# A change to a kernel

A Trainium2 kernel in Tile. Each change is traced through the code before it is run; then its result is given, and at the end why.

## The inputs

From the reference program:

~~~python
D_MODEL = 1024
BATCH = 1
SEQ = 2048
DEPTH = 2
HEAD_DIM = 64
N_HEADS = D_MODEL // HEAD_DIM
MEM_LEN = 256
MEM_HEADS = 4
SB_HEADS = (N_HEADS - MEM_HEADS) // 2
DIFF_HEADS = (N_HEADS - MEM_HEADS) // 2
DIFF_QK_DIM = HEAD_DIM // 2
DIFF_V_DIM = 2 * DIFF_QK_DIM
SWA_Q_HEADS = N_HEADS - MEM_HEADS
SWA_KV_HEADS = SWA_Q_HEADS // 4
SWA_GROUP = SWA_Q_HEADS // SWA_KV_HEADS
WINDOW = 128
BLOCK = 128
ROPE_THETA = 500000.0
ROPE_FRACTION = 4
MIX_WIDTH = N_HEADS * HEAD_DIM
DEEPNORM_ALPHA = (2 * DEPTH) ** 0.25
DEEPNORM_BETA = (8 * DEPTH) ** -0.25
LN_EPS = 1e-5
NEG_BIG = -1e30
N_EVEN = (DEPTH + 1) // 2
N_ODD = DEPTH // 2
EVEN_WIDTHS = (SB_HEADS * HEAD_DIM, SB_HEADS * HEAD_DIM, SB_HEADS * HEAD_DIM,
               DIFF_HEADS * 2 * DIFF_QK_DIM, DIFF_HEADS * 2 * DIFF_QK_DIM, DIFF_HEADS * DIFF_V_DIM,
               MEM_HEADS * HEAD_DIM, MIX_WIDTH)
EVEN_VALUE_SLOTS = (2, 5)
ODD_VALUE_SLOTS = (2,)
EVEN_IN = sum(EVEN_WIDTHS)
ODD_IN = sum(ODD_WIDTHS)
def setup_inputs(seed: int = 0) -> dict:
    key = jax.random.key(seed)
    ks = jax.random.split(key, 16)
    def nrm(k, shape, std):
        return std * jax.random.normal(k, shape, jnp.float32)
    fan = D_MODEL ** -0.5
    x = nrm(ks[0], (BATCH, SEQ, D_MODEL), 1.0)
    mem = nrm(ks[1], (BATCH, MEM_LEN, D_MODEL), 1.0)
    offsets = jax.random.randint(ks[2], (BATCH, 1), 0, 4096, dtype=jnp.int32)
    positions = offsets + jnp.arange(SEQ, dtype=jnp.int32)[None, :]
    memkv_scale = jnp.concatenate([jnp.ones((MEM_HEADS * HEAD_DIM,), jnp.float32),
                                   jnp.full((MEM_HEADS * HEAD_DIM,), DEEPNORM_BETA, jnp.float32)])
    out_std = MIX_WIDTH ** -0.5 * DEEPNORM_BETA
    return {
        'x': x,
        'mem': mem,
        'positions': positions,
        'w_in_even': nrm(ks[3], (N_EVEN, D_MODEL, EVEN_IN), fan) * _col_scale(EVEN_WIDTHS, EVEN_VALUE_SLOTS),
        'w_memkv_even': nrm(ks[4], (N_EVEN, D_MODEL, 2 * MEM_HEADS * HEAD_DIM), fan) * memkv_scale,
        'diff_lambda_even': nrm(ks[5], (N_EVEN, 4, DIFF_QK_DIM), 0.1),
        'diff_subln_even': 1.0 + nrm(ks[6], (N_EVEN, DIFF_V_DIM), 0.02),
        'w_out_even': nrm(ks[7], (N_EVEN, MIX_WIDTH, D_MODEL), out_std),
        'ln_g_even': 1.0 + nrm(ks[8], (N_EVEN, D_MODEL), 0.02),
        'ln_b_even': nrm(ks[9], (N_EVEN, D_MODEL), 0.02),
        'w_in_odd': nrm(ks[10], (N_ODD, D_MODEL, ODD_IN), fan) * _col_scale(ODD_WIDTHS, ODD_VALUE_SLOTS),
        'w_memkv_odd': nrm(ks[11], (N_ODD, D_MODEL, 2 * MEM_HEADS * HEAD_DIM), fan) * memkv_scale,
        'sinks_odd': nrm(ks[12], (N_ODD, SWA_Q_HEADS), 0.5),
        'w_out_odd': nrm(ks[13], (N_ODD, MIX_WIDTH, D_MODEL), out_std),
        'ln_g_odd': 1.0 + nrm(ks[14], (N_ODD, D_MODEL), 0.02),
        'ln_b_odd': nrm(ks[15], (N_ODD, D_MODEL), 0.02),
    }
def setup_inputs(seed=0):
    import zlib
    import numpy as np
    out = dict(_drawn_inputs(seed))
    spreads = {}
    factors = {'mem': 7.758,
     'w_memkv_even': 8.0,
     'diff_lambda_even': 8.0,
     'diff_subln_even': 8.0,
     'ln_g_even': 3.0,
     'ln_b_even': 2.848,
     'w_memkv_odd': 8.0,
     'sinks_odd': 64.0,
     'w_out_odd': 3.693,
     'ln_g_odd': 8.247,
     'ln_b_odd': 8.228}
    for name, (base, spread) in spreads.items():
        noise = np.random.default_rng([zlib.crc32(name.encode()), seed]).standard_normal(out[name].shape)
        drawn = base * np.exp(spread * noise) if base else spread * noise
        out[name] = jnp.asarray(drawn.astype(out[name].dtype))
    for name, factor in factors.items():
        out[name] = (out[name] * factor).astype(out[name].dtype)
    return out
~~~

## The kernel

This version passes the check below. Parts that the changes do not touch are left out, as marked.

~~~python
import math
from contextlib import ExitStack, contextmanager
import concourse.bass as bass
import concourse.tile as tile
from concourse import mybir
F32 = mybir.dt.float32
F32R = mybir.dt.float32r
BF16 = mybir.dt.bfloat16
I32 = mybir.dt.int32
AF = mybir.ActivationFunctionType
ALU = mybir.AluOpType
AX = mybir.AxisListType
S = 2048
D = 1024
P = 128
NB = S // P
TC = 512
NT = S // TC
NEG = -1e30
ALPHA = 4.0 ** 0.25
EPS = 1e-5
LAMBDA_INIT = 0.8 - 0.6 * math.exp(-0.3 * 0)
TWO_PI = 2.0 * math.pi
# ... lines 24 to 26 left out
MAGIC = 12582912.0
MIX = "VP"
EVAC_C = "AAAV"
FILL = 0.95
SHUF_D = [4, 5, 6, 7, 0, 1, 2, 3] + list(range(8, 32))
SHUF_S = [8, 9, 10, 11, 12, 13, 14, 15, 0, 1, 2, 3, 4, 5, 6, 7] + list(range(16, 32))
class Net:
    def __init__(self, ctx, tc, ins, out):
        self.tc = tc
        self.nc = tc.nc
        self.i = ins
        self.out = out
        self.sb = ctx.enter_context(tc.tile_pool(name="sb", bufs=1))
        self.dr = ctx.enter_context(tc.tile_pool(name="dr", bufs=1, space=bass.MemoryType.DRAM))
        self.n = 0
        self.turns = {}
    def nm(self, base):
        self.n += 1
        return f"{base}_{self.n}"
    @contextmanager
    def phase(self, bufs, banks):
        old = getattr(self, "state", None)
        with ExitStack() as ctx:
            pool = ctx.enter_context(self.tc.tile_pool(name=self.nm("ph"), bufs=1, reuse_waits="tile"))
            ps = ctx.enter_context(self.tc.tile_pool(name=self.nm("pp"), bufs=1, space=bass.MemoryType.PSUM, reuse_waits="tile"))
            self.state = ({**(old[0] if old else {}), **{k: (n, pool) for k, n in bufs.items()}}, {k: (n, ps) for k, n in banks.items()})
            yield
        self.state = old
    def t(self, tag, dt=F32, shape=None):
        width = {"big": 2048, "wo": 1024, "row": 2048, "xr": 2048, "ks": 2048, "ex": 2048,  "w": 1024, "w2": 2048, "rx": 1024, "gb": 1024, "kv": 2048, "cs": 1024, "vg": 1024}.get(tag, 512)
        n, pool = self.state[0][tag]
        return pool.tile([P, width] if shape is None else shape, dt, tag=tag, bufs=n, name=self.nm(tag))
    def psum(self, tag, shape=None):
        n, pool = self.state[1][tag]
        return pool.tile([P, 512] if shape is None else shape, F32, tag=tag, bufs=n, name=self.nm("ps" + tag))
    def tiny(self, w=8, dt=F32, tag="tiny", bufs=12):
        return self.sb.tile([P, w], dt, tag=tag, bufs=bufs, name=self.nm(tag))
    def dma(self, out, in_):
        out, in_ = (x.bitcast(F32) if x.dtype == F32R else x for x in (out, in_))
        self.nc.sync.dma_start(out, in_)
    def turn(self, key, pattern):
        k = self.turns.get(key, 0)
        self.turns[key] = k + 1
        return pattern[k % len(pattern)]
    def evac(self, out, in_, pattern="AV"):
        if self.turn(pattern, pattern) == "A":
            self.nc.scalar.copy(out, in_)
        else:
            self.nc.vector.tensor_copy(out, in_)
    def consts(self):
        nc, sb = self.nc, self.sb
        self.ident = sb.tile([P, P], F32, name="ident")
        self.dma(self.ident, self.i["consts"][0])
        self.identb = sb.tile([P, P], BF16, name="identb")
        nc.vector.tensor_copy(self.identb, self.ident)
        self.m_strict = sb.tile([P, P], BF16, name="m_strict")
        self.m_band = sb.tile([P, 2 * P], BF16, name="m_band")
        for k, dst in ((1, self.m_strict), (2, self.m_band[:, :P]), (3, self.m_band[:, P:])):
            t = self.t("c2")
            self.dma(t[:, :P], self.i["consts"][k])
            nc.vector.tensor_copy(dst, t[:, :P])
        self.m_causal = self.m_band[:, P:]
        self.freq = sb.tile([P, 2], F32, name="freq")
        self.dma(self.freq, self.i["freq"])
        self.halfpi = sb.tile([P, 1], F32, name="halfpi")
        nc.vector.memset(self.halfpi, math.pi / 2)
        self.zero = sb.tile([P, 1], F32, name="zero")
        nc.vector.memset(self.zero, 0.0)
        self.fold = sb.tile([P, 64], F32, name="fold")
        nc.vector.tensor_copy(self.fold, self.ident[:, :64])
        nc.vector.tensor_add(self.fold, self.fold, self.ident[:, 64:])
        self.mhalf = sb.tile([P, 8], F32, name="mhalf")
        nc.vector.memset(self.mhalf, -0.5)
        dl = self.t("c2")
        self.dma(dl[:, :128], self.i["dl"].partition_broadcast(P))
        pr = self.t("c2")[:, :64]
        dlv = dl[:, :128].rearrange("p (a b c) -> p a b c", a=2, b=2)
        nc.vector.tensor_mul(pr.rearrange("p (a c) -> p a c", a=2), dlv[:, :, 0, :], dlv[:, :, 1, :])
        sm = self.tiny(2)
        nc.vector.reduce_sum(sm, pr.rearrange("p (a c) -> p a c", a=2), axis=AX.X)
        ex = self.tiny(2)
        nc.scalar.activation(ex, sm, AF.Exp)
        self.nlam = sb.tile([P, 1], F32, name="nlam")
        nc.vector.tensor_sub(self.nlam, ex[:, 1:2], ex[:, 0:1])
        nc.vector.tensor_scalar_add(self.nlam, self.nlam, -LAMBDA_INIT)
        self.subg = sb.tile([P, 1], F32, name="subg")
        sg = self.tiny(1)
        for k in range(2):
            self.dma(sg[64 * k:64 * k + 64], self.i["subln"])
        nc.vector.tensor_scalar_mul(self.subg, sg, 1.0 - LAMBDA_INIT)
        self.sink = sb.tile([1, 12], F32, name="sink")
        self.dma(self.sink, self.i["sinks"].unsqueeze(0))
        self.ones = sb.tile([1, P], F32, name="ones")
        nc.vector.memset(self.ones, 1.0)
    def rope_tables(self, k, sink):
        nc = self.nc
        for t in range(NT):
            posi = self.t("c2", I32)
            self.dma(posi, self.i["pos"][t * TC:(t + 1) * TC].partition_broadcast(P))
            ang = self.t("c2")
            nc.vector.tensor_copy(ang, posi)
# ... lines 128 to 135 left out
            sink(t, n, ang)
    def wtile(self, src):
        nc = self.nc
        raw = self.t("w")
        self.dma(raw, src)
        hi = self.t("w", F32R)
        lo = self.t("w", F32R)
        nc.scalar.copy(hi, raw)
        nc.gpsimd.tensor_sub(lo, raw, hi.bitcast(F32))
        return (hi.rearrange("p (c f) -> p c f", c=8), lo.rearrange("p (c f) -> p c f", c=8))
    def split(self, raw, tag):
        nc = self.nc
        hi, lo = self.t(tag, F32R), self.t(tag, F32R)
        nc.scalar.copy(hi, raw)
        nc.vector.tensor_sub(lo, raw, hi.bitcast(F32))
        return hi, lo
    def load_x(self):
        self.xs = []
        for t in range(NT):
            row = []
            for h in range(2):
                raw = self.t("xr")
                self.dma(raw, self.i["xT"][t, h])
                row.append(self.split(raw, "big"))
            self.xs.append(row)
    def xpart(self, t, c, k, sl=slice(0, 512)):
        v = self.xs[t][c // 4][k].rearrange("p (c t) -> p c t", c=4)
        return v[:, c % 4, sl]
    def proj_t(self, w, t):
        ps = self.psum("mm")
        k = 0
        for c in range(8):
            for a, b in ((0, 0), (0, 1), (1, 0)):
                self.nc.tensor.matmul(ps, w[a][:, c, :], self.xpart(t, c, b), start=(k == 0), stop=(k == 23))
                k += 1
        return ps
    def spill_parts(self, ps, dst, t, scale=None):
        nc = self.nc
        hi = self.t("c2", F32R)
        lo = self.t("c2", F32R)
        if scale is None:
            nc.scalar.copy(hi, ps)
            nc.vector.tensor_sub(lo, ps, hi.bitcast(F32))
        else:
            nc.scalar.mul(hi, ps, scale)
            nc.vector.scalar_tensor_tensor(lo, ps, scale, hi.bitcast(F32), ALU.mult, ALU.subtract)
        self.dma(dst[0, :, t * TC:(t + 1) * TC], hi)
        self.dma(dst[1, :, t * TC:(t + 1) * TC], lo)
    def rope(self, ps, cs, sn, shuf, t):
        nc = self.nc
        sl = slice(t * TC, (t + 1) * TC)
        q = self.t("c2")
        nc.scalar.copy(q, ps)
        sw = self.t("c2")
        nc.vector.stream_shuffle(sw, q, shuf)
        nc.gpsimd.tensor_mul(q, q, cs[:, sl])
        nc.vector.tensor_mul(sw, sw, sn[:, sl])
        nc.vector.tensor_add(q, q, sw)
        return q
    def layer1_proj(self):
        nc, dr = self.nc, self.dr
        W = self.i["we"]
        self.load_x()
        self.rope2 = dr.tile([2, P, S], F32, name="rope2")
        self.sbq = [dr.tile([2, P, S], F32R, name=f"sbq{p}") for p in range(3)]
        self.sbk = [dr.tile([2, P, S], F32R, name=f"sbk{p}") for p in range(3)]
        self.dfq = [dr.tile([2, P, S], F32R, name=f"dfq{p}") for p in range(3)]
        self.dfk = [dr.tile([2, P, S], F32R, name=f"dfk{p}") for p in range(3)]
        self.om = dr.tile([2, P, S], F32, name="om")
        self.v1 = dr.tile([NB, P, 768], F32, name="v1")
        self.silu = [dr.tile([P, S], F32, name=f"silu{f}") for f in range(6)]
        self.m1 = dr.tile([8, P, S], F32, name="m1")
        side = self.memory()
        for p in range(3):
            for base, dst in ((0, self.sbq), (3, self.sbk)):
                w = self.wtile(W[base + p])
                for t in range(NT):
                    self.spill_parts(self.proj_t(w, t), dst[p], t)
                    if p or base:
                        next(side, None)
                        next(side, None)
        for _ in side:
            pass
        for g in range(3):
            self.values(g)
        cd, sd = self.t("xr"), self.t("xr")
        def sink_d(t, ab, ang):
            nc.scalar.activation(sd[:, t * TC:(t + 1) * TC], ang, AF.Sin)
            nc.scalar.activation(cd[:, t * TC:(t + 1) * TC], ab, AF.Sin, bias=self.halfpi, scale=-1.0)
        def sink_s(t, ab, ang):
            nc.scalar.activation(ang, ang, AF.Sin)
            nc.scalar.activation(ab, ab, AF.Sin, bias=self.halfpi, scale=-1.0)
            self.dma(self.rope2[0, :, t * TC:(t + 1) * TC], ab)
            self.dma(self.rope2[1, :, t * TC:(t + 1) * TC], ang)
        self.rope_tables(0, sink_d)
        self.rope_tables(1, sink_s)
        for p in range(3):
            for base, dst in ((9, self.dfq), (12, self.dfk)):
                w = self.wtile(W[base + p])
                for t in range(NT):
                    r = self.rope(self.proj_t(w, t), cd, sd, SHUF_D, t)
                    hi = self.t("c2", F32R)
                    lo = self.t("c2", F32R)
                    nc.scalar.copy(hi, r)
                    nc.gpsimd.tensor_sub(lo, r, hi.bitcast(F32))
                    self.dma(dst[p][0, :, t * TC:(t + 1) * TC], hi)
                    self.dma(dst[p][1, :, t * TC:(t + 1) * TC], lo)
        self.gates(W[20:28], self.silu, self.om, self.m1,
                   [(f, t) for f in range(6) for t in range(NT)] + [(f, t) for t in range(NT) for f in (6, 7)])
    def values(self, g):
        nc = self.nc
        wv = (self.t("xr", F32R, [P, 8, 256]), self.t("xr", F32R, [P, 8, 256]))
        for c in range(0, 8, 4):
            raw = self.t("w", F32, [P, 4, 256])
            self.dma(raw, self.i["wv"][g, :, c:c + 4, :])
            nc.scalar.copy(wv[0][:, c:c + 4, :], raw)
            nc.gpsimd.tensor_sub(wv[1][:, c:c + 4, :], raw, wv[0][:, c:c + 4, :].bitcast(F32))
        for b in range(NB):
            ps = self.psum("mm")
            k = 0
            for c in range(8):
                for x_, w_ in ((0, 0), (0, 1), (1, 0)):
                    lhs = self.xpart(b // 4, c, x_, slice((b % 4) * P, (b % 4 + 1) * P))
                    nc.tensor.matmul(ps[:, :256], lhs, wv[w_][:, c, :], start=(k == 0), stop=(k == 23))
                    k += 1
            v = self.t("c2")
            self.evac(v[:, :256], ps[:, :256])
            self.dma(self.v1[b, :, 256 * g:256 * g + 256], v[:, :256])
    def dup_parts(self, hi, lo, src, hh):
        nc = self.nc
        me, ot = slice(64 * hh, 64 * hh + 64), slice(64 - 64 * hh, 128 - 64 * hh)
        nc.scalar.copy(hi[me], src[me])
        nc.vector.tensor_sub(lo[me], src[me], hi[me].bitcast(F32))
        nc.scalar.copy(hi[ot], hi[me].bitcast(F32))
        nc.vector.tensor_copy(lo[ot], lo[me].bitcast(F32))
    def load_mem(self):
        raw = self.t("xr")
        self.dma(raw, self.i["memT"])
        return [x.rearrange("p (c t) -> p c t", c=8) for x in self.split(raw, "xr")]
    def memkv(self, W, parts):
        nc = self.nc
        mk = self.t("w2", F32R, [P, 4, 2, 256])
        mv = self.t("mv", F32, [P, 2, 256])
        for f in range(2):
            w = self.wtile(W[f])
            ps = self.psum("mm")
            k = 0
            for c in range(8):
                for a, b in ((0, 0), (0, 1), (1, 0)):
                    nc.tensor.matmul(ps[:, :256], w[a][:, c, :], parts[b][:, c, :], start=(k == 0), stop=(k == 23))
                    k += 1
            for hh in range(2):
                self.dup_parts(mk[:, 2 * f + hh, 0, :], mk[:, 2 * f + hh, 1, :], ps[:, :256], hh)
            yield
        for f in range(2):
            w = self.wtile(W[2 + f])
            for b in range(2):
                ps = self.psum("mm")
                k = 0
                for c in range(8):
                    for a, x_ in ((0, 0), (0, 1), (1, 0)):
                        nc.tensor.matmul(ps[:, :P], parts[x_][:, c, b * P:(b + 1) * P], w[a][:, c, :], start=(k == 0), stop=(k == 23))
                        k += 1
                nc.vector.tensor_copy(mv[:, b, f * P:(f + 1) * P], ps[:, :P])
            yield
        self.mkv = mk, mv
    def tblocks(self, blocks, pattern="AV"):
        ps = self.psum("tp")
        n = len(blocks)
        for j, b in enumerate(blocks):
            self.nc.tensor.transpose(ps[:, j * P:(j + 1) * P], b, self.ident)
        o = self.t("wT" if "wT" in self.state[0] else "c2")
        self.evac(o[:, :n * P], ps[:, :n * P], pattern)
        return o
    def softmax_pair(self, z, e, n0):
        nc = self.nc
        nmx = self.tiny(2)
        nc.vector.reduce_max(nmx, z[:, :, n0:], axis=AX.X, negate=True)
        s = self.tiny(2)
        for hh in range(2):
            nc.scalar.activation(e[:, hh, n0:], z[:, hh, n0:], AF.Exp, bias=nmx[:, hh:hh + 1], accum_out=s[:, hh:hh + 1])
        r = self.tiny(2)
        nc.vector.reciprocal(r, s)
        for hh in range(2):
            nc.vector.tensor_scalar_mul(e[:, hh, n0:], e[:, hh, n0:], r[:, hh:hh + 1])
    def mem_qb(self, qs, qcol, mk, mv, pv):
        nc = self.nc
        z = self.psum("z", [P, 2, 256])
        for hh in range(2):
            for k in range(2):
                nc.tensor.matmul(z[:, hh, :], qs[:, hh, qcol], mk[:, hh, k, :], start=(k == 0), stop=(k == 1))
        e = self.t("e" if "e" in self.state[0] else "c2", F32, [P, 2, 256])
        self.softmax_pair(z, e, 0)
        wT = self.tblocks([e[:, hh, b * P:(b + 1) * P] for hh in range(2) for b in range(2)])
        for b in range(2):
            for hh in range(2):
                nc.tensor.matmul(pv[64 * hh:64 * hh + 64, qcol], mv[:, b, 64 * hh:64 * hh + 64],
                                 wT[:, (2 * hh + b) * P:(2 * hh + b + 1) * P], start=(b == 0), stop=(b == 1))
    def load_qstack(self, src, t):
        qs = self.t("qs", F32R, [P, 2, 2, 512])
        for rep in range(2):
            for hh in range(2):
                self.dma(
                    qs[64 * rep:64 * rep + 64, hh, :, :],
                    src[:, 64 * hh:64 * hh + 64, t * TC:(t + 1) * TC].rearrange("k r t -> r k t"))
        return qs
    def stick_breaking(self):
        nc = self.nc
        for p in range(3):
            ks = []
            for hh in range(2):
                k_ = self.t("kv", F32R)
                for part in range(2):
                    self.dma(k_[64 * part:64 * part + 64], self.sbk[p][part, 64 * hh:64 * hh + 64, :])
                ks.append(k_)
            vp = self.t("kv", F32, [P, NB, P])
            self.dma(vp, self.v1[:, :, p * P:(p + 1) * P].rearrange("b k f -> k b f"))
            for t in range(NT - 1, -1, -1):
                qs = self.load_qstack(self.sbq[p], t)
                sl = self.load_silu(self.silu[p], t)
                pv = self.psum("pv")
                for qi in range(3, -1, -1):
                    qb = 4 * t + qi
                    qcol = slice(qi * P, (qi + 1) * P)
                    n = (qb + 1) * P
                    pr = [self.t("row") for _ in range(2)]
                    for hh in range(2):
                        nc.gpsimd.memset(pr[hh][:, n - 1:n], 1.0)
                    for c in range(qb // 4, -1, -1):
                        lo, hi = c * 512, min(n, c * 512 + 512)
                        m = hi - lo
                        ws = []
                        for hh in range(2):
                            z = self.psum("z")
                            diag = hi == n
                            for k in range(2):
                                nc.tensor.matmul(z[:, :m], qs[:, hh, k, qcol], ks[hh][:, lo:hi], start=(k == 0),
                                                 stop=(k == 1 and not diag))
                            if diag:
                                nc.tensor.matmul(z[:, m - P:m], self.identb, self.m_strict, start=False, stop=True)
                            w = self.t("wb")
                            nc.scalar.activation(w[:, :m], z[:, :m], AF.Sigmoid, scale=0.125)
                            nc.scalar.activation(z[:, :m], z[:, :m], AF.Sigmoid, scale=-0.125)
                            s0 = 1 if lo == 0 else 0
                            prr = pr[hh]
                            nc.vector.tensor_tensor_scan(
                                prr[:, lo + s0 - 1:hi - 1][:, ::-1], z[:, s0:m][:, ::-1], self.zero.to_broadcast([P, m - s0]),
                                prr[:, hi - 1:hi], ALU.mult, ALU.add)
                            eng = nc.gpsimd if self.turn("mul", "PPPPV") == "P" else nc.vector
                            eng.tensor_mul(w[:, :m], w[:, :m], prr[:, lo:hi])
                            ws.append(w)
                        wT = [self.tblocks([w[:, j * P:(j + 1) * P] for j in range(m // P)]) for w in ws]
                        for j in range(m // P):
                            blk = c * 4 + j
                            for hh in range(2):
                                nc.tensor.matmul(pv[64 * hh:64 * hh + 64, qcol], vp[:, blk, 64 * hh:64 * hh + 64],
                                                 wT[hh][:, j * P:(j + 1) * P],
                                                 start=(hi == n and j == 0), stop=(c == 0 and j == m // P - 1))
                mt = self.t("c2")
                nc.vector.tensor_mul(mt, pv, sl)
                self.dma(self.m1[p, :, t * TC:(t + 1) * TC], mt)
    def differential(self, filler):
        nc = self.nc
        scale = 32 ** -0.5
        for p in range(3):
# ... lines 401 to 408 left out
            for t in range(NT - 1, -1, -1):
# ... lines 410 to 416 left out
                for qi in range(3, -1, -1):
# ... lines 418 to 423 left out
                    for hc in range(4):
                        e = self.t("row")
                        mn = self.tiny(4, tag="mn", bufs=8)
                        for c in range(nch):
# ... lines 428 to 434 left out
                            nc.vector.tensor_scalar(e[:, lo:hi], z[:, :m], -scale, 3e38 if c == 0 else mn[:, c - 1:c],
                                                    ALU.mult, ALU.min, accum_out=mn[:, c:c + 1])
                        acc = s0[:, 2 * qi + hc // 2:2 * qi + hc // 2 + 1] if hc % 2 == 0 else s1[:, hc // 2:hc // 2 + 1]
                        nc.scalar.activation(e[:, :n], e[:, :n], AF.Exp, bias=mn[:, nch - 1:nch], scale=-1.0, accum_out=acc)
                        rows.append(e)
                    cf = self.tiny(2)
                    nc.vector.reciprocal(cf, s1)
                    nc.vector.scalar_tensor_tensor(cf, s0[:, 2 * qi:2 * qi + 2], self.nlam, cf, ALU.mult, ALU.mult)
                    for hh in range(2):
                        a, b = rows[2 * hh], rows[2 * hh + 1]
                        if self.turn("mix", MIX) == "V":
                            nc.vector.scalar_tensor_tensor(a[:, :n], b[:, :n], cf[:, hh:hh + 1], a[:, :n], ALU.mult, ALU.add)
                        else:
                            nc.gpsimd.tensor_mul(b[:, :n], b[:, :n], cf[:, hh:hh + 1].to_broadcast([P, n]))
                            nc.gpsimd.tensor_add(a[:, :n], a[:, :n], b[:, :n])
                    for c in range(nch):
# ... lines 451 to 453 left out
                        for j in range(nj):
                            blk = c * 4 + j
                            for hh in range(2):
                                nc.tensor.matmul(pv[64 * hh:64 * hh + 64, qcol], vp[:, blk, 64 * hh:64 * hh + 64],
                                                 wT[hh][:, j * P:(j + 1) * P],
                                                 start=(blk == 0), stop=(blk == qb))
                    filler(n)
                uT = self.t("c2")
                nc.scalar.copy(uT, pv)
                tp = self.psum("tp")
                for j in range(4):
                    nc.tensor.transpose(tp[:, j * P:(j + 1) * P], uT[:, j * P:(j + 1) * P], self.ident)
                sq = self.t("c2")
                nc.scalar.activation(sq, tp, AF.Square)
                v = self.tiny(8)
                nc.vector.reduce_sum(v, sq.rearrange("p (h d) -> p h d", d=64), axis=AX.X)
                t0 = self.tiny(8)
                nc.vector.scalar_tensor_tensor(t0, s0, EPS, s0, ALU.mult, ALU.mult)
                nc.vector.scalar_tensor_tensor(v, v, 1.0 / 64, t0, ALU.mult, ALU.add)
                nc.gpsimd.tensor_tensor(v, v, self.mhalf, ALU.pow)
                u = self.t("c2")
                nc.vector.tensor_mul(u.rearrange("p (h d) -> p h d", d=64), tp.rearrange("p (h d) -> p h d", d=64),
                                     v.unsqueeze(2).to_broadcast([P, 8, 64]))
                tb = self.psum("tp")
                for j in range(4):
                    nc.tensor.transpose(tb[:, j * P:(j + 1) * P], u[:, j * P:(j + 1) * P], self.ident)
                mt = self.t("c2")
                nc.vector.scalar_tensor_tensor(mt, tb, self.subg, sl, ALU.mult, ALU.mult)
                self.dma(self.m1[3 + p, :, t * TC:(t + 1) * TC], mt)
    def memory(self):
        parts = self.load_mem()
        for _ in self.memkv(self.i["wme"], parts):
            yield
        mk, mv = self.mkv
        def queries(f, t):
            if t == 0:
                self.mqw = self.wtile(self.i["we"][18 + f])
            q = self.t("c2")
            self.nc.scalar.mul(q, self.proj_t(self.mqw, t), 0.125)
            return f, t, self.qstack_from(q)
        todo = queries(0, 0)
        yield
        for f, t in [(f, t) for f in range(2) for t in range(NT)][1:] + [(None, None)]:
            ready = None
            if f is not None:
                ready = queries(f, t)
                yield
            f_, t_, qs = todo
            pv = self.psum("pv")
            for qi in range(4):
                self.mem_qb(qs, slice(qi * P, (qi + 1) * P), mk[:, 2 * f_:2 * f_ + 2], mv[:, :, f_ * P:(f_ + 1) * P], pv)
                if qi < 3:
                    yield
            o = self.t("c2")
            self.evac(o, pv)
            self.dma(self.om[f_, :, t_ * TC:(t_ + 1) * TC], o)
            yield
            todo = ready
        for _ in self.memkv(self.i["wmo"], parts):
            yield
        self.mk2 = self.dr.tile([P, 4, 2, 256], F32R, name="mk2")
        self.mv2 = self.dr.tile([P, 2, 256], F32, name="mv2")
        self.dma(self.mk2, self.mkv[0])
        self.dma(self.mv2, self.mkv[1])
    def load_wo(self, wsrc, tiles, tag, cols=slice(0, 1024)):
        w = []
        n = cols.stop - cols.start
        for c in tiles:
            raw = self.t("rx", F32, [P, n])
            self.dma(raw, wsrc[c, :, cols])
            wt = self.t(tag, F32R, [P, 2, n])
            self.nc.scalar.copy(wt[:, 0, :], raw)
            self.nc.gpsimd.tensor_sub(wt[:, 1, :], raw, wt[:, 0, :].bitcast(F32))
            w.append(wt)
        return w
    def m_block(self, msrc, spans, tb):
        n = sum(b - a for a, b in spans)
        m, mh, ml = self.t("mp", F32, [P, n, P]), self.t("mp", F32R, [P, n, P]), self.t("mp", F32R, [P, n, P])
        k = 0
        for a, b in spans:
            self.dma(m[:, k:k + b - a], msrc[a:b, :, tb * P:(tb + 1) * P].rearrange("f p t -> p f t"))
            k += b - a
        self.nc.scalar.copy(mh, m)
        self.nc.gpsimd.tensor_sub(ml, m, mh.bitcast(F32))
        return mh, ml
    def out_mm(self, mp, w, hs):
        ps = self.psum("mm")
        n = len(w)
        k = 0
        for c in range(n):
            for a, b in ((0, 0), (0, 1), (1, 0)):
                self.nc.tensor.matmul(ps, mp[a][:, c, :], w[c][:, b, hs], start=(k == 0), stop=(k == 3 * n - 1))
                k += 1
        return ps
    def out_part(self, w, msrc, spans, xres, dst, tb, cols):
        nc = self.nc
        mp = self.m_block(msrc, spans, tb)
        n = cols.stop - cols.start
        r = self.t("rx", F32, [P, n])
        self.dma(r, xres[tb, :, cols])
        nc.vector.scalar_tensor_tensor(r, r, ALPHA, self.out_mm(mp, w, slice(0, n)), ALU.mult, ALU.add)
        self.dma(dst[tb, :, cols], r)
    def out_proj(self, w, msrc, spans, res, alpha, lng, lnb, sink):
        nc = self.nc
        g, b = self.t("gb"), self.t("gb")
        self.dma(g, lng.partition_broadcast(P))
        self.dma(b, lnb.partition_broadcast(P))
        for tb in range(NB - 1, -1, -1):
            mp = self.m_block(msrc, spans, tb)
            r = self.t("rx")
            self.dma(r, res[tb])
            st = self.tiny(12, tag="st", bufs=2)
# ... lines 566 to 584 left out
    def x2_sink(self):
        nc = self.nc
        self.x2 = self.dr.tile([NB, P, D], F32, name="x2")
        self.xraw = {}
        def sink(tb, r):
            self.dma(self.x2[tb], r)
            t, q = tb // 4, tb % 4
            for h in range(2):
                if (t, h) not in self.xraw:
                    self.xraw[t, h] = self.t("ex" if (t, h) == (0, 1) else "big")
                raw = self.xraw[t, h].rearrange("p (c t) -> p c t", c=4)
                ps = self.psum("tp")
                for j in range(4):
                    nc.tensor.transpose(ps[:, j * P:(j + 1) * P], r[:, (4 * h + j) * P:(4 * h + j + 1) * P], self.ident)
                self.evac(raw[:, :, q * P:(q + 1) * P], ps.rearrange("p (c t) -> p c t", c=4))
        return sink
    def qstack_from(self, src):
        nc = self.nc
        qs = self.t("qs" if "qs" in self.state[0] else "w", F32R, [P, 2, 512])
        for hh in range(2):
            me, ot = slice(64 * hh, 64 * hh + 64), slice(64 - 64 * hh, 128 - 64 * hh)
            nc.scalar.copy(qs[me, hh, :], src[me])
            nc.gpsimd.tensor_sub(qs[ot, hh, :], src[me], qs[me, hh, :].bitcast(F32))
        return qs
# ... lines 609 to 611 left out
        cs = self.t("cs", F32, [P, 2, 512])
# ... lines 613 to 621 left out
    def load_silu(self, src, t):
        sl = self.t("sl")
        self.dma(sl, src[:, t * TC:(t + 1) * TC])
        return sl
    def swa_qb(self, qb, head, qs, qcol, ks, vg, pv):
        nc = self.nc
        n0 = P if qb == 0 else 0
        ns = P - 1 if qb == 0 else 0
        z = self.psum("z", [P, 2, 256])
        t, qi = qb // 4, qb % 4
# ... lines 632 to 637 left out
        for hh in range(2):
# ... lines 639 to 651 left out
        for i, b in enumerate(blocks):
            for hh in range(2):
                j = hh * nb + i
                nc.tensor.matmul(pv[64 * hh:64 * hh + 64, qcol], vg[(qb - 1 + b) // 4][:, (qb - 1 + b) % 4, :], wT[:, j * P:(j + 1) * P],
                                 start=(i == 0), stop=(i == nb - 1))
    def gates(self, W, dst, om=None, m1=None, order=None):
        nc = self.nc
        ws = {}
        for f, t in order or [(f, t) for f in range(8) for t in range(NT)]:
            if f not in ws:
                ws[f] = self.wtile(W[f])
            sl = slice(t * TC, (t + 1) * TC)
            ps = self.proj_t(ws[f], t)
            sg = self.t("c2")
            nc.scalar.activation(sg, ps, AF.Sigmoid)
            nc.vector.tensor_mul(sg, ps, sg)
            if om is not None and f >= 6:
                o = self.t("c2")
                self.dma(o, om[f - 6, :, sl])
                nc.vector.tensor_mul(sg, sg, o)
                self.dma(m1[f, :, sl], sg)
            else:
                self.dma(dst[f][:, sl], sg)
    def layer2(self):
        nc = self.nc
        W = self.i["wo"]
        kvs = {}
        wts = {}
        def kv(g, t):
            if t == 0:
                wts["kv"] = self.wtile(W[g])
                kvs[g] = ({}, {})
            ps = self.proj_t(wts["kv"], t)
            vt = self.t("c2")
            nc.vector.tensor_copy(vt[:64], ps[64:])
            r = self.rope2_chunk(ps, t, 1.0)
            ks = self.t("kc", F32R, [P, 2, 512])
            self.dup_parts(ks[:, 0, :], ks[:, 1, :], r, 0)
            tp = self.psum("tp")
            for j in range(4):
                nc.tensor.transpose(tp[:, j * 64:(j + 1) * 64], vt[:64, j * P:(j + 1) * P], self.ident[:64, :64])
            vg = self.t("vg", F32, [P, 4, 64])
            self.evac(vg, tp[:, :256].rearrange("p (j d) -> p j d", j=4))
            kvs[g][0][t], kvs[g][1][t] = ks, vg
        def prep(f, t):
            if t == 0:
                wts["q"] = self.wtile(W[3 + f])
            ps = self.proj_t(wts["q"], t)
            if f < 6:
                q = self.rope2_chunk(ps, t, 0.125)
            else:
                q = self.t("c2")
                nc.scalar.mul(q, ps, 0.125)
                if t == 0:
                    mk = self.t("kc", F32R, [P, 2, 2, 256])
                    mv = self.t("c2", F32, [P, 2, P])
                    self.dma(mk, self.mk2[:, 2 * (f - 6):2 * (f - 6) + 2])
                    self.dma(mv, self.mv2[:, :, (f - 6) * P:(f - 5) * P])
                    kvs[f] = (mk, mv)
            return f, t, self.qstack_from(q)
        def attend(f, t, qs):
            sl = self.load_silu(self.silu2[f], t)
            pv = self.psum("pv")
            for qi in range(4):
                qcol = slice(qi * P, (qi + 1) * P)
                if f < 6:
                    self.swa_qb(4 * t + qi, 2 * f, qs, qcol, *kvs[f // 2], pv)
                else:
                    self.mem_qb(qs, qcol, *kvs[f], pv)
            mt = self.t("c2")
            nc.vector.tensor_mul(mt, pv, sl)
            self.dma(self.m2[f, :, t * TC:(t + 1) * TC], mt)
        for t in range(NT):
            kv(0, t)
        todo = None
        for f in range(8):
            for t in range(NT):
                ready = prep(f, t)
                if todo is not None:
                    attend(*todo)
                    if todo[0] % 2 and todo[0] < 5 and todo[1]:
                        kv(todo[0] // 2 + 1, todo[1] - 1)
                todo = ready
            if f % 2 and f < 5:
                attend(*todo)
                todo = None
                for t in range(2, NT):
                    kv(f // 2 + 1, t)
        attend(*todo)
    def run(self):
        nc, dr, i = self.nc, self.dr, self.i
        with self.phase({"big": 16, "xr": 3, "w": 6, "c2": 9, "w2": 1, "mv": 1}, {"mm": 3, "z": 2, "tp": 2, "pv": 1}):
            self.consts()
            self.layer1_proj()
        with self.phase({"qs": 2, "kv": 6, "row": 5, "wb": 6, "wT": 6, "sl": 2, "c2": 2}, {"z": 4, "tp": 3, "pv": 1}):
            self.stick_breaking()
        self.rp = dr.tile([NB, P, D], F32, name="rp")
        with self.phase({"qs": 2, "kv": 6, "row": 10, "wT": 4, "sl": 1, "c2": 3, "wo": 5, "mp": 3, "rx": 2},
                        {"mm": 1, "z": 4, "tp": 2, "pv": 1}):
            left = [(h, tb) for h in range(2) for tb in range(NB)]
            wo = {}
            done = [0, 0]
            def filler(n):
                done[0] += n
                while left and done[0] * 32 >= done[1] * 3 * 136 * P * FILL:
                    done[1] += 1
                    h, tb = left.pop(0)
                    cols = slice(512 * h, 512 * h + 512)
                    if h not in wo:
                        wo[h] = self.load_wo(i["woute"], (0, 1, 2, 6, 7), "wo", cols)
                    self.out_part(wo[h], self.m1, ((0, 3), (6, 8)), i["x"], self.rp, tb, cols)
            self.differential(filler)
            assert not left
        self.silu2 = [dr.tile([P, S], F32, name=f"silu2_{f}") for f in range(8)]
        self.m2 = dr.tile([8, P, S], F32, name="m2")
        with self.phase({"big": 16}, {}):
            with self.phase({"ex": 1}, {}):
                with self.phase({"mp": 6, "rx": 6, "gb": 2}, {"mm": 4, "tp": 4}):
                    w = self.load_wo(i["woute"], (3, 4, 5), "big")
                    self.out_proj(w, self.m1, ((3, 6),), self.rp, None, i["ln_ge"], i["ln_be"], self.x2_sink())
                with self.phase({"w": 6, "c2": 6}, {"mm": 8}):
                    xs = {t: [self.split(self.xraw[t, h], "big") for h in range(2)] for t in range(NT - 1, -1, -1)}
                    self.xs = [xs[t] for t in range(NT)]
                    first = [(f, t) for t in range(NT - 1, -1, -1) for f in range(2)]
                    self.gates(i["wo"][11:19], self.silu2, order=first + [(f, t) for f in range(2, 8) for t in range(NT)])
            with self.phase({"kc": 5, "qs": 2, "w": 4, "vg": 5, "cs": 1, "sl": 1, "c2": 4, "e": 3, "wT": 3},
                            {"mm": 2, "z": 3, "tp": 2, "pv": 1}):
                self.layer2()
        with self.phase({"big": 8, "mp": 9, "rx": 5, "gb": 2}, {"mm": 8}):
            w = self.load_wo(i["wouto"], range(8), "big")
            self.out_proj(w, self.m2, ((0, 8),), self.x2, ALPHA, i["ln_go"], i["ln_bo"],
                          lambda tb, r: self.dma(self.out[tb], r))
def build(tc, ins, out):
    with ExitStack() as ctx:
        net = Net(ctx, tc, ins, out)
        net.run()
    return net
def layout(inputs):
    import numpy as np
    a = {k: np.asarray(v) for k, v in inputs.items()}
    def tiles(w):
        k, n = w.shape
        return np.ascontiguousarray(w.reshape(k // P, P, n // P, P).transpose(2, 1, 0, 3).reshape(n // P, P, -1))
    x = a["x"][0]
    we, wo = a["w_in_even"][0], a["w_in_odd"][0]
    cq, ck, cv, cm, cg = (wo[:, s:e] for s, e in ((0, 768), (768, 960), (960, 1152), (1152, 1408), (1408, 2432)))
    kv = np.concatenate([np.concatenate([ck[:, 64 * g:64 * g + 64], cv[:, 64 * g:64 * g + 64]], 1) for g in range(3)], 1)
    q, k = np.arange(P)[:, None], np.arange(P)[None, :]
    consts = np.stack([np.eye(P), np.where(k < q, 0.0, NEG), np.where(k > q, 0.0, NEG), np.where(k <= q, 0.0, NEG)]).astype(np.float32)
# ... lines 801 to 813 left out
        "we": tiles(we),
        "wv": np.ascontiguousarray(np.concatenate([we[:, 768:1152], we[:, 1920:2304]], 1).reshape(8, P, 3, 256).transpose(2, 1, 0, 3)),
        "wo": tiles(np.concatenate([kv, cq, cm, cg], 1)),
        "wme": tiles(a["w_memkv_even"][0]),
        "wmo": tiles(a["w_memkv_odd"][0]),
# ... lines 819 to 828 left out
def kernel(**inputs):
# ... lines 830 to 833 left out
    for name, arr in layout(inputs).items():
        arrays[f"in_{name}_dram"] = arr
        args[name] = nc.dram_tensor(f"in_{name}_dram", arr.shape, mybir.dt.from_np(arr.dtype), kind="ExternalInput").ap()
    out = nc.dram_tensor("out_0_dram", (NB, P, D), F32, kind="ExternalOutput").ap()
# ... lines 838 to 842 left out
~~~

## The check

Each version is built for the chip and then run in the instruction-level simulator with its race detector on. The run must end, and the outputs must be finite and agree with the reference within bounds. A version can fail by a data race, a semaphore race, a deadlock, NaN or inf, wrong values, a read of memory that it has not written, or a refusal by the build. The simulator fills memory that was never written with NaN and refuses most reads of bytes that still belong to an earlier tile. Tile gives a tile its slot at its first write; tiles of one tag take their slots in the order in which the code first writes them, while other ready work may be reordered; a deadlock over slots is found when the kernel is built.

## Change 1, to the kernel above

~~~diff
--- before.py
+++ after.py
@@ -53,7 +53,7 @@
             yield
         self.state = old
     def t(self, tag, dt=F32, shape=None):
-        width = {"big": 2048, "wo": 1024, "row": 2048, "xr": 2048, "ks": 2048, "ex": 2048,  "w": 1024, "w2": 2048, "rx": 1024, "gb": 1024, "kv": 2048, "cs": 1024, "vg": 1024}.get(tag, 512)
+        width = {"big": 2048, "wo": 1024, "row": 2048, "xr": 2048, "ks": 2048, "ex": 2048,  "w": 1024, "mk": 1024, "rx": 1024, "gb": 1024, "kv": 2048, "cs": 1024, "vg": 1024}.get(tag, 512)
         n, pool = self.state[0][tag]
         return pool.tile([P, width] if shape is None else shape, dt, tag=tag, bufs=n, name=self.nm(tag))
     def psum(self, tag, shape=None):
@@ -150,13 +150,19 @@
         nc.vector.tensor_sub(lo, raw, hi.bitcast(F32))
         return hi, lo
     def load_x(self):
+        nc = self.nc
         self.xs = []
         for t in range(NT):
             row = []
             for h in range(2):
                 raw = self.t("xr")
-                self.dma(raw, self.i["xT"][t, h])
-                row.append(self.split(raw, "big"))
+                hi, lo = self.t("big", F32R), self.t("big", F32R)
+                n = 2048 if t else 512
+                for c in range(0, 2048, n):
+                    self.dma(raw[:, c:c + n], self.i["xT"][t, h, :, c:c + n])
+                    nc.scalar.copy(hi[:, c:c + n], raw[:, c:c + n])
+                    nc.vector.tensor_sub(lo[:, c:c + n], raw[:, c:c + n], hi[:, c:c + n].bitcast(F32))
+                row.append((hi, lo))
             self.xs.append(row)
     def xpart(self, t, c, k, sl=slice(0, 512)):
         v = self.xs[t][c // 4][k].rearrange("p (c t) -> p c t", c=4)
@@ -195,6 +201,7 @@
     def layer1_proj(self):
         nc, dr = self.nc, self.dr
         W = self.i["we"]
+        w0 = self.wtile(W[0])
         self.load_x()
         self.rope2 = dr.tile([2, P, S], F32, name="rope2")
         self.sbq = [dr.tile([2, P, S], F32R, name=f"sbq{p}") for p in range(3)]
@@ -205,19 +212,34 @@
         self.v1 = dr.tile([NB, P, 768], F32, name="v1")
         self.silu = [dr.tile([P, S], F32, name=f"silu{f}") for f in range(6)]
         self.m1 = dr.tile([8, P, S], F32, name="m1")
-        side = self.memory()
-        for p in range(3):
-            for base, dst in ((0, self.sbq), (3, self.sbk)):
-                w = self.wtile(W[base + p])
-                for t in range(NT):
-                    self.spill_parts(self.proj_t(w, t), dst[p], t)
-                    if p or base:
-                        next(side, None)
-                        next(side, None)
+        self.mq = dr.tile([2, NT, P, 2, TC], F32R, name="mq")
+        self.consts()
+        parts = self.load_mem()
+        kvs = self.memkv(self.i["wme"], parts, ("mk", "mv"), lambda *a: None)
+        self.mk2 = dr.tile([2, P, 2, 2, 256], F32R, name="mk2")
+        self.mv2 = dr.tile([P, 2, 256], F32, name="mv2")
+        side = None
+        for k, (row, dst) in enumerate([(0, self.sbq[0]), (3, self.sbk[0]), (18, 0), (19, 1), (1, self.sbq[1]), (4, self.sbk[1]),
+                                        (2, self.sbq[2]), (5, self.sbk[2])]):
+            w = w0 if k == 0 else self.wtile(W[row])
+            for t in range(NT):
+                ps = self.proj_t(w, t)
+                if row >= 18:
+                    q = self.t("c2")
+                    nc.scalar.mul(q, ps, 0.125)
+                    self.dma(self.mq[dst, t], self.qstack_from(q))
+                else:
+                    self.spill_parts(ps, dst, t)
+                if side is not None:
+                    next(side, None)
+            next(kvs)
+            if k == 3:
+                side = self.memory(*self.mkv)
+                kvs = self.memkv(self.i["wmo"], parts, ("w", "c2"), lambda f, m: self.dma(self.mk2[f] if f < 2 else self.mv2, m))
+        for g in range(3):
+            self.values(g, side)
         for _ in side:
             pass
-        for g in range(3):
-            self.values(g)
         cd, sd = self.t("xr"), self.t("xr")
         def sink_d(t, ab, ang):
             nc.scalar.activation(sd[:, t * TC:(t + 1) * TC], ang, AF.Sin)
@@ -242,7 +264,7 @@
                     self.dma(dst[p][1, :, t * TC:(t + 1) * TC], lo)
         self.gates(W[20:28], self.silu, self.om, self.m1,
                    [(f, t) for f in range(6) for t in range(NT)] + [(f, t) for t in range(NT) for f in (6, 7)])
-    def values(self, g):
+    def values(self, g, side):
         nc = self.nc
         wv = (self.t("xr", F32R, [P, 8, 256]), self.t("xr", F32R, [P, 8, 256]))
         for c in range(0, 8, 4):
@@ -261,6 +283,8 @@
             v = self.t("c2")
             self.evac(v[:, :256], ps[:, :256])
             self.dma(self.v1[b, :, 256 * g:256 * g + 256], v[:, :256])
+            if b % 3 == 2:
+                next(side, None)
     def dup_parts(self, hi, lo, src, hh):
         nc = self.nc
         me, ot = slice(64 * hh, 64 * hh + 64), slice(64 - 64 * hh, 128 - 64 * hh)
@@ -272,10 +296,10 @@
         raw = self.t("xr")
         self.dma(raw, self.i["memT"])
         return [x.rearrange("p (c t) -> p c t", c=8) for x in self.split(raw, "xr")]
-    def memkv(self, W, parts):
-        nc = self.nc
-        mk = self.t("w2", F32R, [P, 4, 2, 256])
-        mv = self.t("mv", F32, [P, 2, 256])
+    def memkv(self, W, parts, tags, done):
+        nc = self.nc
+        mk = []
+        mv = self.t(tags[1], F32, [P, 2, 256])
         for f in range(2):
             w = self.wtile(W[f])
             ps = self.psum("mm")
@@ -284,8 +308,11 @@
                 for a, b in ((0, 0), (0, 1), (1, 0)):
                     nc.tensor.matmul(ps[:, :256], w[a][:, c, :], parts[b][:, c, :], start=(k == 0), stop=(k == 23))
                     k += 1
+            m = self.t(tags[0], F32R, [P, 2, 2, 256])
             for hh in range(2):
-                self.dup_parts(mk[:, 2 * f + hh, 0, :], mk[:, 2 * f + hh, 1, :], ps[:, :256], hh)
+                self.dup_parts(m[:, hh, 0, :], m[:, hh, 1, :], ps[:, :256], hh)
+            mk.append(m)
+            done(f, m)
             yield
         for f in range(2):
             w = self.wtile(W[2 + f])
@@ -297,8 +324,10 @@
                         nc.tensor.matmul(ps[:, :P], parts[x_][:, c, b * P:(b + 1) * P], w[a][:, c, :], start=(k == 0), stop=(k == 23))
                         k += 1
                 nc.vector.tensor_copy(mv[:, b, f * P:(f + 1) * P], ps[:, :P])
+            if f == 1:
+                self.mkv = mk, mv
+                done(2, mv)
             yield
-        self.mkv = mk, mv
     def tblocks(self, blocks, pattern="AV"):
         ps = self.psum("tp")
         n = len(blocks)
@@ -480,41 +509,23 @@
                 mt = self.t("c2")
                 nc.vector.scalar_tensor_tensor(mt, tb, self.subg, sl, ALU.mult, ALU.mult)
                 self.dma(self.m1[3 + p, :, t * TC:(t + 1) * TC], mt)
-    def memory(self):
-        parts = self.load_mem()
-        for _ in self.memkv(self.i["wme"], parts):
-            yield
-        mk, mv = self.mkv
-        def queries(f, t):
-            if t == 0:
-                self.mqw = self.wtile(self.i["we"][18 + f])
-            q = self.t("c2")
-            self.nc.scalar.mul(q, self.proj_t(self.mqw, t), 0.125)
-            return f, t, self.qstack_from(q)
-        todo = queries(0, 0)
-        yield
-        for f, t in [(f, t) for f in range(2) for t in range(NT)][1:] + [(None, None)]:
-            ready = None
-            if f is not None:
-                ready = queries(f, t)
-                yield
-            f_, t_, qs = todo
+    def memory(self, mk, mv):
+        room = self.t("xr", F32R, [P, 2, 2, 512])
+        chunks = [(f, t) for f in range(2) for t in range(NT)]
+        def load(k):
+            self.dma(room[:, k % 2], self.mq[chunks[k][0], chunks[k][1]])
+        load(0)
+        for k, (f, t) in enumerate(chunks):
             pv = self.psum("pv")
             for qi in range(4):
-                self.mem_qb(qs, slice(qi * P, (qi + 1) * P), mk[:, 2 * f_:2 * f_ + 2], mv[:, :, f_ * P:(f_ + 1) * P], pv)
-                if qi < 3:
-                    yield
-            o = self.t("c2")
-            self.evac(o, pv)
-            self.dma(self.om[f_, :, t_ * TC:(t_ + 1) * TC], o)
-            yield
-            todo = ready
-        for _ in self.memkv(self.i["wmo"], parts):
-            yield
-        self.mk2 = self.dr.tile([P, 4, 2, 256], F32R, name="mk2")
-        self.mv2 = self.dr.tile([P, 2, 256], F32, name="mv2")
-        self.dma(self.mk2, self.mkv[0])
-        self.dma(self.mv2, self.mkv[1])
+                if qi == 1 and k < 7:
+                    load(k + 1)
+                self.mem_qb(room[:, k % 2], slice(qi * P, (qi + 1) * P), mk[f], mv[:, :, f * P:(f + 1) * P], pv)
+                if qi == 3:
+                    o = self.t("c2")
+                    self.evac(o, pv)
+                    self.dma(self.om[f, :, t * TC:(t + 1) * TC], o)
+                yield
     def load_wo(self, wsrc, tiles, tag, cols=slice(0, 1024)):
         w = []
         n = cols.stop - cols.start
@@ -705,7 +716,7 @@
                 if t == 0:
                     mk = self.t("kc", F32R, [P, 2, 2, 256])
                     mv = self.t("c2", F32, [P, 2, P])
-                    self.dma(mk, self.mk2[:, 2 * (f - 6):2 * (f - 6) + 2])
+                    self.dma(mk, self.mk2[f - 6])
                     self.dma(mv, self.mv2[:, :, (f - 6) * P:(f - 5) * P])
                     kvs[f] = (mk, mv)
             return f, t, self.qstack_from(q)
@@ -740,8 +751,7 @@
         attend(*todo)
     def run(self):
         nc, dr, i = self.nc, self.dr, self.i
-        with self.phase({"big": 16, "xr": 3, "w": 6, "c2": 9, "w2": 1, "mv": 1}, {"mm": 3, "z": 2, "tp": 2, "pv": 1}):
-            self.consts()
+        with self.phase({"big": 16, "xr": 3, "w": 6, "c2": 9, "mk": 2, "mv": 1}, {"mm": 3, "z": 2, "tp": 2, "pv": 1}):
             self.layer1_proj()
         with self.phase({"qs": 2, "kv": 6, "row": 5, "wb": 6, "wT": 6, "sl": 2, "c2": 2}, {"z": 4, "tp": 3, "pv": 1}):
             self.stick_breaking()
~~~

### Trace

1. The diff, hunk by hunk.
   - `t`: width key `"w2"` becomes `"mk": 1024`.
   - `load_x`: DMA, copy and subtract in column pieces for t = 0. Touches `xr`, `big`.
   - `layer1_proj`: `w0` built first; new DRAM tile `mq`; `consts()` and `load_mem()` moved here; `mk2`/`mv2` declared earlier, `mk2` as [2,P,2,2,256]; one loop over eight weight rows drives `kvs` and `side`.
   - `values`: takes `side`, steps it when `b % 3 == 2`.
   - `memkv`: one K tile per f, tags and a `done` callback as arguments, `self.mkv` set before the last yield.
   - `memory`: one `xr` tile `room`, reloaded from `mq`.
   - `layer2`: reads `self.mk2[f - 6]`.
   - `run`: `"w2": 1` becomes `"mk": 2`; `consts()` removed.

2. Space. Old `w2`: one tile [P,4,2,256], 2048 words, 8 KiB. New `mk`: two tiles [P,2,2,256], 1024 words each, again 8 KiB. `room` is [P,2,2,512] = 2048 words, the `xr` size; the `wmo` K tile in `w` is 1024 words; `mv` in `c2` is 512. No tag grows, and PSUM stays 3+2+2+1 = 8 banks.

3. `load_x`. For t = 0, n = 512 and c = 0, 512, 1024, 1536; for t ≥ 1, n = 2048 and c = 0 only. All 2048 columns of `raw`, `hi` and `lo` are written either way. The source `self.i["xT"][t, h, :, c:c + n]` needs axes [t, h, P, 2048]. The layout line for `xT` is left out; the old `self.dma(raw, self.i["xT"][t, h])` into a [P,2048] tile agrees with it. `big` takes 4 × 2 × 2 = 16 tiles in 16 slots. The ScalarE and VectorE operands are plain SBUF slices.

4. Does anything use a constant before the moved `consts()`? `wtile` and `load_x` read none of `ident`, `zero`, `halfpi`. The first `self.ident` use is `tblocks` inside `side`, after `consts()`. Closed by the call's position ahead of the loop.

5. Stepping of `kvs`. `memkv` has four yields: f = 0, 1 for K, then f = 0, 1 for V. `next(kvs)` runs at k = 0, 1, 2, 3. The fourth step executes `self.mkv = mk, mv` before its yield, so `self.memory(*self.mkv)` at k == 3 gets `wme`'s tiles; as arguments they survive the later overwrite. The `wmo` generator is stepped at k = 4, 5, 6, 7: K0, K1, V0, V1. `done(0, m)`, `done(1, m)` and `done(2, mv)` therefore all run, filling `mk2[0]`, `mk2[1]` and `mv2`. No `next(kvs)` is made on an exhausted generator, so no StopIteration arises.

6. Stepping of `side`. It has 8 chunks × 4 = 32 yields. At k = 4..7, four t each gives 16 steps. In `values`, b = 2, 5, 8, 11, 14 gives 5 per g, 15 in all: 31. `for _ in side` takes the last one, whose qi == 3 branch evacuates chunk 7 to `om[1, :, 1536:2048]`. All of `om` is written before `gates` reads it.

7. Contents of `mq`. Row 18 at k = 2 writes `mq[0, t]`, row 19 at k = 3 writes `mq[1, t]`, t = 0..3. `side` first runs at k = 4, after all eight stores in program order. `mq` is a DRAM tile of the `dr` pool, so Tile tracks the write-to-read dependence. A DMA that reads what an earlier one wrote must wait for that one's completion, not share its queue; Tile generates that wait.
   Shapes: `qstack_from` returns [P,2,512], `mq[f, t]` is [P,2,TC], `room[:, j]` is [P,2,512]. `self.dma` bitcasts both float32r sides.

8. `room` as a two-half buffer. `load(0)` fills half 0. In chunk 0 at qi == 1, `load(1)` fills half 1, first read in chunk 1. In chunk 1 at qi == 1, `load(2)` overwrites half 0, last read by chunk 0's qi == 3 matmuls, earlier in program order. In chunk 3 (f = 0, t = 3), `load(4)` fetches `mq[1, 0]`. In chunk 6, `load(7)`; chunk 7 skips because `k < 7` fails. Is the overwrite ordered behind the PE reads? Both go through the same tile, so the WAR dependence is recorded. The two halves are disjoint.

9. Slots of `xr`, three of them. The eight `raw` tiles of `load_x` turn over. `load_mem` then takes raw, hi, lo: three. After the split raw is dead; hi and lo live until the `wmo` V1 matmuls at k = 7. `room`, first written at k = 4 t = 0, takes the third slot. `values(0)` writes `wv[0]`, `wv[1]`, whose slots come from hi and lo, last read before `values` in the code. `values(1)` needs two more while `room` is still live: could it wait on `room`, whose last reads come later?
   That would be a cycle if slots rotated strictly. But layer2 of the passing code holds `mv` in `c2` (4 slots) over four chunks that each take several `c2` tiles, which strict rotation would block; allocation is from a free pool. `values(1)` then reuses `values(0)`'s two slots, and `values(2)` the same. `cd` and `sd` follow the drain of `side`, when `room` is dead.

10. Slots of `w`, six. `w0`: raw, hi, lo. Between projections at most hi, lo of the row plus raw, hi, lo of the `memkv` weights and, for `wmo`, one K tile `m`: six at worst, and by then the row's hi and lo have had their last read (the row loop over t has ended). For rows 18 and 19, hi, lo plus transient `qstack_from` tiles. No holder waits on a later tile.

11. Slots of `mk`, `mv`, `c2`. `mk` gets exactly two tiles and `mv` one; neither tag is requested again, as `wmo` uses `("w", "c2")`. The `wmo` `mv` in `c2` is first written at k = 6 and ends with the store at k = 7: one of nine held while `spill_parts`, `e`, `wT` and `o` turn over. Its four [P,128] pieces (b = 0, 1 by f = 0, 1) are all written before `done(2, mv)`.

12. Attention operands. `mem_qb` reads `mk[:, hh, k, :]`; the argument is `mk[f]`, [P,2,2,256], written by `dup_parts(m[:, hh, 0, :], m[:, hh, 1, :], ...)` for both hh. Old index `2 * f + hh` equals pair f, head hh. `mv[:, :, f*P:(f+1)*P]` is unchanged. `pv` (one bank) is evacuated at qi == 3 before the next chunk asks for it; `values` uses `mm` only, so stepping `side` there puts no open group in a shared bank.

13. Row map: (0, sbq0), (3, sbk0), (1, sbq1), (4, sbk1), (2, sbq2), (5, sbk2) match the old `W[base + p]`. `W[18 + f]` matches the old query weights, with the same 0.125 scale.

14. Layer2: `self.mk2[f - 6]` is [P,2,2,256], equal to `mk` from `kc`, and holds what `done(f - 6, m)` stored. `mv2` keeps its layout.

15. Weighing. No step left a fault. The riskiest new access is `room` being held over all of `values` with only three `xr` slots; it closes on `parts` dying at k = 7, plus free-pool allocation. The reload of a `room` half closes on the tracked WAR. What remains is the unseen shape of `xT`. The forecast is a pass.

Verdict before the run: it passes the check (chance of passing: 88 in 100).

### Result

The version passed the check.

## Why change 1 passed

A near version deadlocked:

~~~text
DeadlockException: Deadlock detected!
Tile w2_164_1180 (needed by I-1213, InstTensorCopy from kernel.py::293) is waiting for a slot of tag 'w2' of pool 'ph_1' (bufs=1); all of that tag's slots are held by w2_53_337.
Tile w_316_2038 (needed by I-2040, InstTensorTensor from kernel.py::144) is waiting for a slot of tag 'w' of pool 'ph_1' (bufs=6); all of that tag's slots are held by w_265_1740, w_266_1741, w_270_1798, w_271_1799, w_314_2035, w_315_2037.
Tile psmm_268_1770 (needed by I-1771, InstMatmult from kernel.py::323) is waiting for a slot of tag 'mm' of pool 'pp_2' (bufs=3); all of that tag's slots are held by psmm_169_1188, psmm_218_1466, psmm_267_1744.
[cut]
~~~

From that version to this one (the hunks that bear on the fault; 4 others are left out):

~~~diff
--- before.py
+++ after.py
@@ -234,9 +236,5 @@
             if k == 3:
                 side = self.memory(*self.mkv)
-                kvs = self.memkv(self.i["wmo"], parts)
-        self.mk2 = dr.tile([P, 4, 2, 256], F32R, name="mk2")
-        self.mv2 = dr.tile([P, 2, 256], F32, name="mv2")
-        self.dma(self.mk2, self.mkv[0])
-        self.dma(self.mv2, self.mkv[1])
+                kvs = self.memkv(self.i["wmo"], parts, ("w", "c2"), lambda f, m: self.dma(self.mk2[f] if f < 2 else self.mv2, m))
         for g in range(3):
             self.values(g, side)
@@ -299,8 +297,8 @@
         self.dma(raw, self.i["memT"])
         return [x.rearrange("p (c t) -> p c t", c=8) for x in self.split(raw, "xr")]
-    def memkv(self, W, parts):
-        nc = self.nc
-        mk = self.t("w2", F32R, [P, 4, 2, 256])
-        mv = self.t("mv", F32, [P, 2, 256])
+    def memkv(self, W, parts, tags, done):
+        nc = self.nc
+        mk = []
+        mv = self.t(tags[1], F32, [P, 2, 256])
         for f in range(2):
             w = self.wtile(W[f])
@@ -311,6 +309,9 @@
                     nc.tensor.matmul(ps[:, :256], w[a][:, c, :], parts[b][:, c, :], start=(k == 0), stop=(k == 23))
                     k += 1
+            m = self.t(tags[0], F32R, [P, 2, 2, 256])
             for hh in range(2):
-                self.dup_parts(mk[:, 2 * f + hh, 0, :], mk[:, 2 * f + hh, 1, :], ps[:, :256], hh)
+                self.dup_parts(m[:, hh, 0, :], m[:, hh, 1, :], ps[:, :256], hh)
+            mk.append(m)
+            done(f, m)
             yield
         for f in range(2):
@@ -326,4 +327,5 @@
             if f == 1:
                 self.mkv = mk, mv
+                done(2, mv)
             yield
     def tblocks(self, blocks, pattern="AV"):
@@ -750,5 +752,5 @@
     def run(self):
         nc, dr, i = self.nc, self.dr, self.i
-        with self.phase({"big": 16, "xr": 3, "w": 6, "c2": 9, "w2": 1, "mv": 1}, {"mm": 3, "z": 2, "tp": 2, "pv": 1}):
+        with self.phase({"big": 16, "xr": 3, "w": 6, "c2": 9, "mk": 2, "mv": 1}, {"mm": 3, "z": 2, "tp": 2, "pv": 1}):
             self.layer1_proj()
         with self.phase({"qs": 2, "kv": 6, "row": 5, "wb": 6, "wT": 6, "sl": 2, "c2": 2}, {"z": 4, "tp": 3, "pv": 1}):
~~~

The easiest place to break is the second K/V set. `side = self.memory(*self.mkv)` keeps the first set in use through `self.values(g, side)`, while the `wmo` set is built at k = 4 to 7.

In the near version both calls asked for `self.t("w2", ...)` with `"w2": 1` and `"mv": 1`. The message says w2_164_1180 waits for the slot that w2_53_337 holds. That holder is freed only by the last `mem_qb`, later in the code. Likely, psmm_169_1188 and psmm_218_1466 hold the two unevacuated K products and psmm_267_1744 a V product waiting for `mv`. With all three `mm` slots held, the projections stop. The remaining steps of `side` take `c2` tiles behind theirs, so the first set is never released.

Here `("w", "c2")` sends the second set elsewhere. Each K tile goes out by `done(f, m)` at once and V by `done(2, mv)`. `mk` has two slots for exactly the two `wme` tiles.

The earlier passing kernel had `"w2": 1` too, but its `wmo` loop ran after every `mem_qb` in the same generator. The rule, that a tile waits for a free slot of its tag, comes from the message.

On a chip. No chip run of this version is shown, and a pass in the simulator leaves that open.

The trace in hindsight. The forecast was right. Step 11 decided it: `mk` is requested twice, `mv` once, and "neither tag is requested again, as `wmo` uses `("w", "c2")`". Steps 5, 6 and 10 support it: four plus four steps of `kvs`, and 16 + 15 + 1 = 32 steps of `side` recount correctly. Only the last sentence of step 10 is too broad: in `wtile`, `raw` is held until the subtract that first writes `lo`, a later `w` tile. The conclusion stands, since six slots cover that need.

Step 15 ranked `room` as the riskiest access. No printed hunk touches `memory`, so the near version likely already had `room`, and the lines of its message that are printed name only `w2`, `w` and `mm`; the second K/V set was the tighter place.

Step 3 rested on the left-out layout of `xT`, and step 9 on an inference about free-pool allocation. The result settles that both are accepted here.

To carry over. When a change interleaves a second build of a tile with the remaining readers of the first, count the tag's slots against both lifetimes. Check that the second can get a slot of its tag while the first is still held.
